# A change to a kernel

A Trainium2 kernel in raw Bass. Each change is traced through the code before it is run; then its result is given, and at the end why.

## The inputs

From the reference program:

~~~python
D_MODEL = 1024
BATCH = 1
SEQ = 1024
DEPTH = 2
CHUNK = 64
Q_BLOCK = 128
RMS_EPS = 1e-6
N_BUCKETS = 32
MAX_DISTANCE = 128
A_HEADS = 4
A_HEAD_DIM = 64
A_V_DIM = 2 * A_HEAD_DIM
A_WIDTH = A_HEADS * A_V_DIM
B_HEADS = 8
B_HEAD_DIM = 64
B_WIDTH = B_HEADS * B_HEAD_DIM
IDX_HEADS = 8
IDX_DIM = 64
TOPK_MAX = 256
BIAS_HEADS = A_HEADS + B_HEADS
L0_WIDTH = A_WIDTH + B_WIDTH
L0_SIZES = (A_HEADS * 2 * A_HEAD_DIM, A_HEADS * 2 * A_HEAD_DIM, A_WIDTH,
            B_WIDTH, B_HEAD_DIM, B_HEAD_DIM,
            IDX_HEADS * IDX_DIM, IDX_DIM, IDX_HEADS,
            L0_WIDTH)
L0_COLS = sum(L0_SIZES)
C_HEADS = 16
C_NOPE = 64
C_ROPE = 32
C_V = 64
Q_LORA = 384
KV_LORA = 256
C_WIDTH = C_HEADS * C_V
ROPE_THETA = 10000.0
L1_SIZES = (Q_LORA, KV_LORA, C_ROPE, C_WIDTH)
L1_COLS = sum(L1_SIZES)
N_EVEN = (DEPTH + 1) // 2
N_ODD = DEPTH // 2
DEPTH_2 = 1
HEAD_DIM = 64
MIX_WIDTH = D_MODEL
ATTN_WIDTH = MIX_WIDTH // 2
FOURIER_WIDTH = MIX_WIDTH - ATTN_WIDTH
Q_PER_KV = 4
def setup_inputs(seed=0):
    out = dict(first_inputs(seed))
    for name, value in second_inputs(seed + 1).items():
        if name != "x":
            out[name + "_2"] = value
    return out
def setup_inputs(seed=0):
    import zlib
    import numpy as np
    out = dict(_drawn_inputs(seed))
    spreads = {}
    factors = {'e_norm': 3.543,
     'e_lam_k1': 5.14,
     'e_lam_q2': 5.408,
     'e_subln': 7.591,
     'o_norm': 8.0,
     'o_q_norm': 8.0,
     'o_kv_norm': 8.0,
     'final_norm': 2.769,
     'rel_bias_2': 4.604,
     'b_ada_2': 3.554,
     'norm_mix_g_2': 8.0,
     'norm_ffn_g_2': 8.0,
     'b_fourier_2': 8.0,
     'q_norm_g_2': 8.0,
     'k_norm_g_2': 8.0,
     'sink_2': 8.0}
    for name, (base, spread) in spreads.items():
        noise = np.random.default_rng([zlib.crc32(name.encode()), seed]).standard_normal(out[name].shape)
        drawn = base * np.exp(spread * noise) if base else spread * noise
        out[name] = __import__('jax').numpy.asarray(drawn.astype(out[name].dtype))
    for name, factor in factors.items():
        out[name] = (out[name] * factor).astype(out[name].dtype)
    return out
~~~

## The kernel

This version passes the check below. Parts that the changes do not touch are left out, as marked.

~~~python
import math
from contextlib import ExitStack
import numpy as np
import concourse.bass as bass
from concourse import mybir
F32 = mybir.dt.float32
F32R = mybir.dt.float32r
I32 = mybir.dt.int32
U32 = mybir.dt.uint32
ALU = mybir.AluOpType
ACT = mybir.ActivationFunctionType
AX = mybir.AxisListType
P = 128
SEQ = 1024
D = 1024
NB = SEQ // P
KD = D // P
EPS = 1e-6
# ... lines 19 to 22 left out
A_HEADS, A_DIM, A_V = 4, 64, 128
B_HEADS, B_DIM = 8, 64
LAM_INIT = 0.8 - 0.6 * math.exp(-0.3 * 0)
C_HEADS, C_NOPE, C_ROPE, C_V = 16, 64, 32, 64
C_DIM = C_NOPE + C_ROPE
Q_LORA, KV_LORA = 384, 256
W_HEADS, W_KV, W_DIM = 8, 2, 64
EXPERTS, CAP, FF = 16, 128, 1024
REL_LEN, REL_ZERO = 512, 255
class Core:
    def __init__(self, nc, ctx):
        self.nc, self.ctx = nc, ctx
        self.scope = ctx
        self.taken = []
    def sb(self, name, shape, dtype=F32):
        return self.scope.enter_context(self.nc.sbuf_tensor(name, shape, dtype))
    def sem(self, name):
        self.taken.append(self.nc.alloc_semaphore(name=name))
        return self.taken[-1]
    def clear_semaphores(self):
        self.nc.clear_and_free_semaphores(self.taken)
        self.nc.all_engine_barrier()
        self.taken = []
# ... lines 46 to 51 left out
        self.sem, self.n, self.eng = core.sem(name), 0, None
# ... lines 53 to 58 left out
def rows(ap):
    return ap.rearrange("(k p) n -> p k n", p=P)
# ... lines 61 to 70 left out
        self.dot, self.ex, self.ready = k.sem("tb_dot"), k.sem("tb_exp"), k.sem("tb_rows")
        self.link = Chain(k, "tb_chain")
# ... lines 73 to 83 left out
        nc, ps = self.nc, self.t.ps
# ... lines 85 to 88 left out
        nc, link, ps, rows_ = self.nc, self.link, self.t.ps, self.t.bias_rows
        link.eng = e
# ... lines 91 to 95 left out
        nc, link = self.nc, self.link
# ... lines 97 to 106 left out
        nc, link, neg = self.nc, self.link, self.t.neglam
# ... lines 108 to 112 left out
    def __init__(self, k, tag, t, src, gain, hT, ndim=D, keep=None, mod=None, copy_d=None, pre_gain=None, banks=range(4), xbuf=None,
                 split=None, junk=None, whole=None):
        self.nc, self.t, self.src, self.gain, self.hT, self.ndim = k.nc, t, src, gain, hT, ndim
        self.mod, self.copy_d, self.pre_gain, self.keep, self.banks = mod, copy_d, pre_gain, keep, banks
        self.kc = ndim // P
        per = min(4, self.kc)
# ... lines 119 to 127 left out
        self.junk = k.sb(f"{tag}_junk", [P, ndim])[:] if junk is None else junk
        self.gcol = k.sb(f"{tag}_g", [P, self.kc])
        self.eps = k.sb(f"{tag}_eps", [P, 1])
        self.stat = k.sb(f"{tag}_stat", [P, 3, 2 * NB])
        self.g_in, self.eps_set = k.sem(f"{tag}_gin"), k.sem(f"{tag}_eps")
        self.squares = k.sem(f"{tag}_sq")
        self.root = k.sem(f"{tag}_root")
        self.scaled = k.sem(f"{tag}_scaled")
        self.turned, self.moved = k.sem(f"{tag}_turned"), k.sem(f"{tag}_moved")
        self.out = k.sems(f"{tag}_out", self.BUFS) if copy_d is not None else None
        self.link = Chain(k, f"{tag}_chain")
        self.n_roots = 0
        self.split, self.done, self.per = split, self.moved, self.NG
# ... lines 141 to 161 left out
        last = b - self.BUFS
# ... lines 163 to 170 left out
    def store(self, e):
        for b in range(NB):
            e.wait_ge(self.scaled if self.pre_gain is None else self.pre_done, b + 1)
            e.dma_start(self.copy_d[b * P:(b + 1) * P, :], self.X(b)).then_inc(self.out[b % self.BUFS], 16)
        for i in range(self.BUFS):
            e.wait_ge(self.out[i], 16 * len(range(i, NB, self.BUFS)))
# ... lines 177 to 183 left out
        self.nc.scalar.activation(self.junk, self.X(b), ACT.Square, accum_out=self.stat[:, 0, col]).then_inc(self.squares, 1)
# ... lines 185 to 196 left out
        for _ in self.dve_steps(e):
            pass
    def dve_steps(self, e):
        nc, link, t, stat = self.nc, self.link, self.t, self.stat
        link.eng = e
# ... lines 202 to 259 left out
        k.scope = scope
        norm = Norm(k, *args)
        block = scope.enter_context(k.nc.Block())
        @block.sync
        def _(e):
            norm.load_gains(e)
            if norm.keep is None:
                for b in range(NB):
                    norm.load(e, b)
        @block.gpsimd
        def _(e):
            if norm.copy_d is not None:
                norm.store(e)
        @block.scalar
        def _(e):
            for b in range(NB):
                norm.act(e, b)
        @block.vector
        def _(e):
            norm.dve(e)
        @block.tensor
        def _(e):
            for b in range(NB):
                norm.pe(e, b)
class Strip:
    def __init__(self, kind, n, loads, put, slot=None, tile=None, of=None):
        self.kind, self.n, self.loads, self.put, self.slot, self.tile, self.of = kind, n, loads, put, slot, tile, of
# ... lines 287 to 293 left out
    def __init__(self, k, tag, t, hT, kc, strips, wbuf, banks, norm=None, sequence=None):
        self.k, self.t, self.hT, self.kc, self.strips, self.w, self.banks = k, t, hT, kc, strips, wbuf, banks
        self.norm = norm
        self.w_in = k.sems(f"{tag}_win", len(wbuf))
        self.made = k.sem(f"{tag}_made")
        self.put = k.sem(f"{tag}_put")
        self.sequence = sequence or [(i, j) for i, s in enumerate(strips) for j in range(s.groups)]
        self.turn = {item: g for g, item in enumerate(self.sequence)}
# ... lines 302 to 315 left out
    def sp(self, e, after=()):
# ... lines 317 to 342 left out
        nc, hT = self.k.nc, self.hT
        s, w, g = self.strips[i], self.w[self.slot[i]], self.turn[i, j]
        bank = self.banks[g % len(self.banks)]
# ... lines 346 to 385 left out
        high = [k.sb(f"{tag}_wh{i}", [P, KD, n], F32R) for i, n in enumerate(wide)]
        Projection.__init__(self, k, tag, t, None, KD, strips, high, banks, norm)
        self.raw, self.high_at = raw, high_at
# ... lines 389 to 391 left out
        n, (_, ap) = self.strips[i].n, self.strips[i].loads[0]
# ... lines 393 to 427 left out
        bank = self.banks[g % len(self.banks)]
# ... lines 429 to 445 left out
def put_T(nc, dst, c0=0):
# ... lines 447 to 450 left out
def put_K(nc, dst, c0=0, c1=None):
# ... lines 452 to 469 left out
        self.ready = k.sem(f"{tag}_gready")
        self.stored = k.sems(f"{tag}_gst", 2)
# ... lines 472 to 493 left out
    def __init__(self, block, maps, values, chunk=None, joined=False, out=None, after=None):
        self.block, self.maps, self.values, self.chunk, self.joined = block, maps, values, chunk, joined
        self.out, self.after = out, after
# ... lines 497 to 502 left out
        self.n, self.bank, self.engine, self.moved, self.slot, self.used = n, 4 + n % 2, engine, moved, slot, used
class PairAttention:
    def __init__(self, k, tag, t, pairs, scale, tiled, lhs_out, w_out, w_in, gate_in, add_end, q_ready=None, mover=None,
                 gate=None, aside=None, heads=0, gain=None, gained=None, tiles={}):
        self.k, self.t, self.pairs, self.scale, self.tiled = k, t, pairs, scale, tiled
        self.lhs_out, self.w_out, self.w_in, self.gate_in, self.add_end = lhs_out, w_out, w_in, gate_in, add_end
        self.q_ready, self.gate, self.aside, self.heads, self.gain, self.gained = q_ready, gate, aside, heads, gain, gained
        self.per = len(pairs) // NB
        self.order = [pairs[i * self.per].block for i in range(NB)]
        mover = mover or (lambda side: "act")
        sb, sem = k.sb, k.sem
# ... lines 514 to 517 left out
        self.stat = sb(f"{tag}_stat", [P, 6, 8])
# ... lines 519 to 521 left out
        self.ready, self.turned, self.inverse = sem(f"{tag}_ready"), sem(f"{tag}_turned"), sem(f"{tag}_inverse")
# ... lines 523 to 526 left out
        self.made, self.y_half, self.y_done = sem(f"{tag}_out_made"), sem(f"{tag}_y_half"), sem(f"{tag}_y_done")
        self.y_stored = k.sems(f"{tag}_y_stored", 2)
# ... lines 529 to 531 left out
        self.link = Chain(k, f"{tag}_dve_chain")
# ... lines 533 to 565 left out
        n, at = divmod(u, self.per)
# ... lines 567 to 573 left out
        for u, side in heads:
# ... lines 575 to 581 left out
        for c, side, u in sorted(todo):
# ... lines 583 to 590 left out
        for side in pair.sides:
# ... lines 592 to 685 left out
    def move(self, e, engine, u, g):
        pair = self.pairs[u]
        n = pair.groups[g][1] * P
        for side in pair.sides:
# ... lines 690 to 695 left out
            dst, src = self.pT[x.slot][:, 0:n], self.t.ps[:, x.bank, 0:n]
# ... lines 697 to 700 left out
    def act_exp(self, e, u, side):
# ... lines 702 to 704 left out
        if u >= 2:
            e.wait_ge(self.turned, self.turned_by[u - 2])
        if m.sink is not None:
            nc.scalar.activation(self.stat[:, 4, s], m.sink, ACT.Exp, bias=self.stat[:, 1, s])
        nc.scalar.activation(self.p[2 * (u % 2) + side][:, 0:pair.width], self.S(u, side)[:, 0:pair.width], ACT.Exp,
                             bias=self.stat[:, 1, s], scale=self.scale,
                             accum_out=self.stat[:, 2, s]).then_inc(self.exped, 1)
    def act_y(self, e, pieces):
        nc, t = self.k.nc, self.t
        for n, h, c in pieces:
# ... lines 715 to 723 stand in the diff
                self.act_exp(e, nxt, 0)
            if cur:
                self.act_y(e, self.pieces(cur - 1))
# ... lines 727 to 733 left out
    def dve_top(self, e, u, side):
        nc, link, st, pair = self.k.nc, self.link, self.stat, self.pairs[u]
# ... lines 736 to 739 left out
        def add_max(c, tile):
            part = S[:, c:c + tile.shape[1]]
# ... lines 742 to 765 left out
        nc, link, st, pair = self.k.nc, self.link, self.stat, self.pairs[u]
# ... lines 767 to 781 left out
        both = slice(2 * u % 8, 2 * u % 8 + 2)
# ... lines 783 to 804 left out
        dst, r = self.mixT[n % 2][:, pair.chunk, :], self.scale_out[:]
# ... lines 806 to 811 left out
        self.link.eng = e
# ... lines 813 to 826 left out
    def load_gate(self, e, n, half, gateT_d):
        if n:
            if half == 0 and self.heads:
                e.wait_ge(self.moved["dve"], self.turns[self.per * (n - 1) + self.heads + 2, "mix"].moved)
            else:
                e.wait_ge(self.mixed, self.per * (n - 1) + self.per // 2 * (half + 1))
        c = slice(half * KD // 2, (half + 1) * KD // 2)
# ... lines 834 to 845 stand in the diff
def offset_bias(tensor_ap, heads, first, n):
    return bass.AP(tensor_ap.tensor, heads[0] * P * REL_LEN + REL_ZERO - first,
# ... lines 848 to 855 left out
def layer0(k, a, t):
    with ExitStack() as persist:
        k.scope = persist
# ... lines 859 to 866 left out
        bias = k.sb("l0_bias", [P, A_HEADS + B_HEADS, 2 * P])
# ... lines 868 to 874 left out
    k.scope = scope
# ... lines 876 to 901 left out
    logits, cut, used = k.sem("l0_logits"), k.sem("l0_relu"), k.sem("l0_relu_used")
    b_in, rel_out = k.sem("l0_bias_in"), k.sems("l0_rel_out", 2)
    link = Chain(k, "l0_dve")
# ... lines 905 to 908 left out
    first = [(KI, 1), (QI, 4), (QI, 5), (QI, 6), (QI, 7), (WI, 1)]
# ... lines 910 to 913 left out
    made = chosen = 0
# ... lines 915 to 927 left out
        block = s.enter_context(nc.Block())
# ... lines 929 to 948 left out
        def _(e):
            e.wait_ge(tables.ready, 2)
            e.wait_ge(pr.made, pr.turn[KA, 0] + 1)
            e.dma_start(t.rel1_d, t.bias_rows[0:12, :].unsqueeze(1).broadcast_to([12, P, REL_LEN])).then_inc(rel_out[0], 16)
            e.dma_start(t.rel2_d, t.bias_rows[32:40, :].unsqueeze(1).broadcast_to([8, P, REL_LEN])).then_inc(rel_out[1], 16)
            gate.pool(e)
            e.wait_ge(b_in, 16)
            nc.gpsimd.memset(bias[0:CHUNK, :, P + CHUNK:2 * P], NEG)
            e.wait_ge(rel_out[1], 16)
# ... lines 958 to 1079 left out
            def link(ins):
                nonlocal ops
                ops += 1
                ins.then_inc(done, 1)
                e.wait_ge(done, ops)
# ... lines 1085 to 1109 left out
        def add_end(e, n, y):
            e.wait_ge(x_in[n % 2], 16 * (n // 2 + 1))
            return nc.gpsimd.tensor_tensor(y[:], y[:], xb[n % 2][:], ALU.add)
# ... lines 1113 to 1133 left out
        def _(e):
            at.pe(e)
        @block.scalar
        def _(e):
            at.act(e)
        @block.vector
        def _(e):
            at.dve(e)
        @block.gpsimd
        def _(e):
            e.wait_ge(gain_in, 16)
            nc.gpsimd.tensor_scalar(subln[:], subln[:], 1.0 - LAM_INIT, None, ALU.mult).then_inc(gained, 1)
            for n in range(NB):
                norm_a(e, n)
                if n:
                    at.pool(e, n - 1)
            at.pool(e, NB - 1)
# ... lines 1151 to 1191 left out
        def _(e):
            nq.load_gains(e)
            nkv.load_gains(e)
            pr.sp(e, (1, 5))
            for c in range(KV_LORA // P):
                e.wait_ge(pr.lows, 2 * G1 + c + 1)
                for i in range(2):
                    e.dma_start(wkv[c][:, i, :].rearrange("p (h n) -> p h n", n=C_NOPE),
                                a["o_w_ukv"][0][c * P:(c + 1) * P, :].rearrange("p (h i n) -> p i h n", i=2, n=C_NOPE)[:, i]).then_inc(wkv_in, 16)
        @block.vector
        def _(e):
            for b in norm.dve_steps(e):
                if b == 1:
                    pr.dve_low(e, 0)
                if b == 5:
                    pr.dve_low(e, 1)
            pr.dve_low(e, G0)
            for b in nq.dve_steps(e):
                if b == 1:
                    pr.dve_low(e, G1)
            nkv.dve(e)
        @block.gpsimd
        def _(e):
            gate.pool(e)
        @block.tensor
        def _(e):
            for item in pr.order():
                if len(item) == 1:
                    norm.pe(e, item[0])
                else:
                    pr.pe_group(e, *item)
                    if item[0] == G0 and item[1]:
                        nq.pe(e, item[1] - 1)
                    elif item == (G1, 0):
                        nq.pe(e, NB - 1)
                    elif item[0] == G1:
                        nkv.pe(e, item[1] - 1)
            nkv.pe(e, NB - 1)
# ... lines 1230 to 1266 left out
        def _(e):
            e.dma_start(cos[:], a["c_cos"].rearrange("(b p) n -> p b n", p=P)).then_inc(rope_in, 16)
            e.dma_start(sin[:], a["c_sin"].rearrange("(b p) n -> p b n", p=P)).then_inc(rope_in, 16)
            e.dma_start(wq[:], rows(a["o_w_uq"][0])).then_inc(wq_in, 16)
            for b in range(NB):
                e.wait_ge(qmoved, 4 * (b + 1))
                e.dma_start(t.qT_d[b], qT[b % 2][:].rearrange("p h n -> p (h n)")).then_inc(stored[b % 2], 16)
            for i in range(2):
                e.wait_ge(stored[i], 16 * (NB // 2))
# ... lines 1276 to 1438 left out
def layer1_attend(k, a, t, kT, v, room, room1, room2, room3, room4):
    nc = k.nc
    with ExitStack() as scope:
# ... lines 1442 to 1467 left out
        def add_end(e, n, y):
            if n == 0:
                e.wait_ge(w_in, 16)
            e.wait_ge(x_in[n % 2], 16 * (n // 2 + 1))
            return nc.gpsimd.tensor_tensor(y[:], y[:], xb[n % 2][:], ALU.add)
# ... lines 1473 to 1503 left out
        def _(e):
            at.pe(e)
        @block.scalar
        def _(e):
            ada.act(e)
            at.act(e)
        @block.vector
        def _(e):
            at.dve(e)
            ada.dve(e)
        @block.gpsimd
        def _(e):
            ada.start(e)
            first = [ada.steps * sum(b + 5 for b in order[:n]) // sum(b + 5 for b in order) for n in range(NB + 1)]
            for n in range(NB):
                for i in range(first[n], first[n + 1]):
                    ada.step(e, i)
                if n:
                    at.pool(e, n - 1)
            at.pool(e, NB - 1)
class ModulationRows:
    NM = 6 * KD
    def __init__(self, k, t):
        self.nc, self.t = k.nc, t
        self.m_row = k.sb("mod_rows", [self.NM, P])
        self.turned, self.moved, self.out = (k.sem(f"mod_{n}") for n in ("turned", "moved", "out"))
    def pe(self):
        self.nc.tensor.transpose(self.t.ps[0:self.NM, 7, 0:P], self.t.mod[:], self.t.ident[:]).then_inc(self.turned, 1)
    def act(self, e):
        e.wait_ge(self.turned, 1)
        self.nc.scalar.activation(self.m_row[:], self.t.ps[0:self.NM, 7, 0:P], ACT.Copy).then_inc(self.moved, 1)
    def store(self, e):
        e.wait_ge(self.moved, 1)
# ... lines 1537 to 1548 stand in the diff
            hT = [k.sb(f"m_hT{part}", [P, KD, SEQ], F32R) for part in "hl"]
            raw = [k.sb(f"m_raw{i}", [P, KD // 2, 512]) for i in range(2)]
            norm = Norm(k, "nm", t, t.x2_d, a["norm_mix_g_2_col"], None, D, None,
                        (t.mod[:, KD:2 * KD], t.mod[:, 0:KD]), t.x3_d, a["final_norm"], split=hT, junk=ufT[:, 0, :],
                        whole=[ufT[:, i, :].rearrange("p (c n) -> p c n", n=P) for i in (1, 2)])
# ... lines 1554 to 1567 left out
            def _(e):
                pr.sp(e, (1, 5))
            @block.vector
            def _(e):
                for b in norm.dve_steps(e):
                    if b == 2:
                        pr.dve_low(e, 0)
                    if b == 6:
                        pr.dve_low(e, 1)
                pr.dve_low(e, 2)
            @block.gpsimd
            def _(e):
                total.store(e)
                norm.store(e)
                total.stored(e)
            @block.tensor
            def _(e):
                total.pe()
                e.wait_ge(total.moved, 1)
                pr.pe(e)
            @block.scalar
            def _(e):
                total.act(e)
                pr.act(e)
        k.scope = persist
        yfT = k.sb("m_yfT", [P, 4, SEQ])
# ... lines 1594 to 1600 stand in the diff
    QUARTER = SEQ // 4
    order = [2 * j + b for b in range(2) for j in range(4)]
    with ExitStack() as scope:
# ... lines 1604 to 1614 left out
        seq_in, small = k.sems("f_seq_in", 2), k.sem("f_small_in")
# ... lines 1616 to 1619 left out
        summed, mean, root, normed, turned, moved = (k.sem(f"f_{n}") for n in ("summed", "mean", "root", "normed", "turned", "moved"))
# ... lines 1621 to 1623 left out
        def _(e):
            e.dma_start(chan[:], a["c_chan"]).then_inc(small, 16)
            e.dma_start(wf[:].rearrange("c (g d) -> c g d", d=64), a["w_fourier_2"][0].rearrange("g c d -> c g d")).then_inc(small, 16)
            e.dma_start(bcol[:], a["b_fourier_2_col"]).then_inc(small, 16)
            for i in range(2):
                for g, n in ((gq, "q_norm_g_2"), (gk, "k_norm_g_2")):
                    e.dma_start(g[64 * i:64 * i + 64, :], a[n][0].unsqueeze(1), allow_slow_non_contiguous=True).then_inc(small, 16)
            for i, n in enumerate(("c_seq_cos", "c_seq_sin")):
                e.dma_start(seq[i][:].rearrange("p b r m -> p b (r m)"), rows(a[n])).then_inc(seq_in[i], 16)
        @block.gpsimd
        def _(e):
            nc.gpsimd.memset(bd[:].rearrange("p a b c -> p (a b c)"), 0.0).then_inc(zero, 1)
            e.wait_ge(zero, 1)
# ... lines 1637 to 1698 left out
        def _(e):
# ... lines 1700 to 1720 left out
            for b in range(NB):
                for x, n, at in ((qtok, W_HEADS, 0), (ktok, W_KV, W_HEADS)):
                    link(nc.vector.tensor_tensor(sq[:, 0:n * W_DIM], x[:, b, :], x[:, b, :], ALU.mult))
                    link(nc.vector.reduce_sum(ms[:, 0, b, at:at + n], sq[:, 0:n * W_DIM].rearrange("p (h d) -> p h d", d=W_DIM), AX.X))
            nc.vector.tensor_scalar(ms[:, 1, :, :], ms[:, 0, :, :], 1.0 / W_DIM, EPS, ALU.mult, ALU.add).then_inc(mean, 1)
            e.wait_ge(root, 1)
            link(nc.vector.reciprocal(ms[:, 3, :, :], ms[:, 2, :, :]))
            for b in range(NB):
                for x, n, at in ((qtok, W_HEADS, 0), (ktok, W_KV, W_HEADS)):
# ... lines 1730 to 1736 stand in the diff
        bias = k.sb("w_bias", [P, W_HEADS, 3 * P])
        wo = k.sb("w_wo", [P, KD, D])
        xb = [k.sb(f"w_xb{i}", [P, D]) for i in range(2)]
        g1 = k.sb("w_g1", [P, D])
        sink = k.sb("w_sink", [P, W_HEADS])
        w_in, b_in = k.sem("w_wo_in"), k.sem("w_bias_in")
        x_in = k.sems("w_x_in", 2)
        scaled = k.sem("w_scaled")
        pairs = []
        for b in range(NB):
# ... lines 1747 to 1749 left out
            for c in range(W_HEADS // 2):
# ... lines 1751 to 1756 left out
                pairs.append(Pair(b, maps, lambda j, side, k0=k0, kv=kv: v[:, k0 + j, kv * W_DIM:(kv + 1) * W_DIM], c))
        def add_end(e, b, y):
            nc.gpsimd.tensor_tensor(y[:], y[:], g1[:], ALU.mult).then_inc(scaled, 1)
            e.wait_ge(scaled, b + 1)
            e.wait_ge(x_in[b % 2], 16 * (b // 2 + 1))
# ... lines 1762 to 1768 stand in the diff
            e.dma_start(bias[:, :, :], offset_bias(t.rel2_d, range(8), P, 3 * P)).then_inc(b_in, 16)
            e.dma_start(sink[:], a["sink_2"].broadcast_to([P, W_HEADS])).then_inc(b_in, 16)
            e.dma_start(wo[:], rows(a["w_out_2"][0])).then_inc(w_in, 16)
            e.dma_start(g1[:], t.mod_d[2 * D:3 * D].unsqueeze(0).broadcast_to([P, D])).then_inc(w_in, 16)
            for b in range(NB):
                if b >= 2:
                    e.wait_ge(at.y_done, b - 1)
# ... lines 1776 to 1783 stand in the diff
        @block.scalar
        def _(e):
            e.wait_ge(b_in, 32)
            at.act(e)
        @block.vector
# ... lines 1789 to 1813 stand in the diff
    GATE, UP, DOWN = range(3)
    def __init__(self, k, a):
# ... lines 1816 to 1830 stand in the diff
        if m == self.GATE:
            return 6 * x - 2 if x else 0
        return 6 * x + 6 if x + 1 < EXPERTS else 6 * x + 4
# ... lines 1834 to 1840 stand in the diff
                if self.at(x, m) == n // 2 * 2:
                    self.load(e, n, m, x)
    def high(self, e, n):
        if n < self.N:
            i = n % self.SLOTS
            e.wait_ge(self.w_in[n % self.RAWS], 16 * (n // self.RAWS + 1))
# ... lines 1847 to 1940 stand in the diff
    w_used, w_split = weights.used, weights.split
    done = lambda x, m: weights.at(x, m) + 2
# ... lines 1943 to 1958 stand in the diff
        block = scope.enter_context(nc.Block())
# ... lines 1960 to 1966 stand in the diff
                    e.wait_ge(w_split, n - RAWS + 1)
                weights.load_at(e, n)
            with e.Fori(1, EXPERTS // 2 - 1) as pair:
                for n in range(12):
                    m = (DOWN, UP, GATE)[n // 2 % 3]
                    e.wait_ge(w_split, pair * 12 + (n - RAWS + 1))
                    weights.load(e, n, m, pair * 2 + (n // 6 + {DOWN: -1, UP: 0, GATE: 1}[m]))
            for n in range(weights.N - 12, weights.N):
                e.wait_ge(w_split, n - RAWS + 1)
# ... lines 1976 to 2054 left out
        def _(e):
            def rows_x(x):
                if x < EXPERTS:
                    if x:
                        e.wait_ge(xready, x)
                    for c in range(KD):
                        e.wait_ge(xturn, 2 * x + c // 4 + 1)
                        last = nc.scalar.activation(xf[:, c, :], ps[:, 4 + c // 4, (c % 4) * P:(c % 4 + 1) * P], ACT.Identity,
                                                    scale=gain[:, c:c + 1], bias=t.mod[:, 3 * KD + c:3 * KD + c + 1])
                    last.then_inc(xmoved, 1)
                    e.wait_ge(xmoved, x + 1)
                    if x >= 2:
                        e.wait_ge(w_used, done(x - 2, UP))
                    nc.scalar.activation(flat(xT[x % 2][0][:]), flat(xf[:]), ACT.Copy).then_inc(xhigh, 1)
            def first_of_h(x):
                if x < EXPERTS:
                    e.wait_ge(w_used, done(x, GATE))
# ... lines 2072 to 2078 stand in the diff
            first_of_h(0)
            for x in range(EXPERTS):
                weights.high(e, 6 * x + 5)
# ... lines 2082 to 2084 left out
                for i in range(2):
# ... lines 2086 to 2088 left out
                    nc.scalar.activation(flat(hT[0][:, 4 * i:4 * i + 4, :]), ps[:, 2 + i, :], ACT.Copy).then_inc(hhigh, 1)
# ... lines 2090 to 2094 left out
                weights.high(e, 6 * x + 10)
        @block.vector
        def _(e):
            def low_x(x):
                if x < EXPERTS:
# ... lines 2100 to 2107 stand in the diff
                weights.low(e, n)
            for x in range(EXPERTS):
                weights.low(e, 6 * x + 5)
# ... lines 2111 to 2114 left out
                nc.vector.tensor_tensor(h[:], h[:], ps[:, 2:4, :].rearrange("p a n -> p (a n)"), ALU.mult).then_inc(hready, 1)
                weights.low(e, 6 * x + 6)
                for i in range(2):
                    e.wait_ge(hhigh, 2 * x + i + 1)
                    part = slice(4 * i, 4 * i + 4)
# ... lines 2120 to 2149 left out
def constants():
# ... lines 2151 to 2161 left out
    turn = 2 * np.pi * (np.arange(64)[:, None] * np.arange(64)[None, :] % 64) / 64
# ... lines 2163 to 2166 left out
    turn = 2 * np.pi * (np.arange(SEQ // 4)[:, None] * freq[None, :] % SEQ) / SEQ
# ... lines 2168 to 2170 left out
def build_program(nc, a, out):
    with ExitStack() as ctx:
        k = Core(nc, ctx)
        t = shared(k)
        t.out = out
        layer0(k, a, t)
# ... lines 2177 to 2185 stand in the diff
        "b_fourier_2", "q_norm_g_2", "k_norm_g_2", "sink_2", "w_out_2", "w_router_2", "w_gate_2", "w_up_2", "w_down_2"]
def laid_out(inputs):
    arrays = {n: np.ascontiguousarray(inputs[n]) for n in _INS}
# ... lines 2189 to 2202 left out
~~~

## The check

Each version is built for the chip and then run in the instruction-level simulator with its race detector on. The run must end, and the outputs must be finite and agree with the reference within bounds. A version can fail by a data race, a semaphore race, a deadlock, NaN or inf, wrong values, a read of memory that it has not written, or a refusal by the build. The simulator fills memory that was never written with NaN and refuses most reads of bytes that still belong to an earlier tile. The race detector takes semaphore waits and drains, with what follows from them, as order. Queue order serves between TensorE's matmuls and transposes, except in the row-tile case below; on another engine it does not order a compute instruction's write after an earlier compute instruction's read, whatever the distance. It also counts as data races, when nothing orders them, two engines on one PSUM bank and 32-partition quadrant, reads included; two matmuls from different row tiles of one tiling mode into one bank and quadrant; and two Pool instructions in which different Q7 cores both read or both write the same 16 partitions, the cores being counted from each operand's start partition. A wait on an engine's compute instruction covers its earlier compute instructions. Most reads of SBUF or PSUM bytes last written under another tensor's name are refused, padding included.

## Change 1, to the kernel above

~~~diff
--- before.py
+++ after.py
@@ -715,9 +715,9 @@
             if c < KD - 1:
                 continue
             e.wait_ge(self.made, 2 * n + h + 1)
-            if n >= 2 and h == 0:
+            if n >= len(self.y) and h == 0:
                 e.wait_ge(self.y_stored[n % 2], 16 * (n // 2))
-            nc.scalar.activation(self.y[n % 2][:, h * 512:(h + 1) * 512], t.ps[:, 7, :], ACT.Copy).then_inc(self.y_half, 1)
+            nc.scalar.activation(self.y[n % len(self.y)][:, h * 512:(h + 1) * 512], t.ps[:, 7, :], ACT.Copy).then_inc(self.y_half, 1)
     def act(self, e):
         for _, nxt, cur in self.steps():
             if nxt is not None:
@@ -834,12 +834,12 @@
         e.dma_start(self.gate[:, c, :], gateT_d[self.order[n], :, c, :]).then_inc(self.gate_in[half], 16)
     def pool(self, e, n):
         e.wait_ge(self.y_half, 2 * (n + 1))
-        self.add_end(e, n, self.y[n % 2]).then_inc(self.y_done, 1)
+        self.add_end(e, n, self.y[n % len(self.y)]).then_inc(self.y_done, 1)
         e.wait_ge(self.y_done, n + 1)
     def store(self, e, n, dst):
         b = self.order[n]
         e.wait_ge(self.y_done, n + 1)
-        e.dma_start(dst[b * P:(b + 1) * P, :], self.y[n % 2][:]).then_inc(self.y_stored[n % 2], 16)
+        e.dma_start(dst[b * P:(b + 1) * P, :], self.y[n % len(self.y)][:]).then_inc(self.y_stored[n % 2], 16)
     def stored(self, e):
         for i in range(2):
             e.wait_ge(self.y_stored[i], 16 * (NB // 2))
@@ -1537,12 +1537,10 @@
         e.dma_start(self.t.mod_d.rearrange("(j p) -> j p", p=P), self.m_row[:]).then_inc(self.out, 16)
     def stored(self, e):
         e.wait_ge(self.out, 16)
-def mixing(k, a, t):
+def mixing(k, a, t, ufT, qtok):
     with ExitStack() as persist:
         k.scope = persist
         v = k.sb("m_v", [P, NB, W_KV * W_DIM])
-        ufT = k.sb("m_ufT", [P, 4, SEQ])
-        qtok = k.sb("m_q", [P, NB, W_HEADS * W_DIM])
         ktok = k.sb("m_k", [P, NB, W_KV * W_DIM])
         with ExitStack() as inner:
             k.scope = inner
@@ -1594,7 +1592,8 @@
         qT = k.sb("m_qT", [P, 4, SEQ])
         kk = k.sb("m_kk", [P, W_KV, SEQ])
         fourier_stage(k, a, t, ufT, yfT, qtok, ktok, qT, kk)
-        window_attend(k, a, t, yfT, qT, kk, v)
+        keep = [x[:].rearrange("p c n -> p (c n)")[:, i * D:(i + 1) * D] for x in (ufT, qtok) for i in range(4)]
+        return keep, window_attend(k, a, t, yfT, qT, kk, v, keep)
 def fourier_stage(k, a, t, ufT, yfT, qtok, ktok, qT, kk):
     nc, ps = k.nc, t.ps
     PAIRS = 4
@@ -1730,7 +1729,7 @@
                     view = x[:, b, :].rearrange("p (h d) -> p h d", d=W_DIM)
                     link(nc.vector.tensor_tensor(view, view, ms[:, 3, b, at:at + n].unsqueeze(2).broadcast_to([P, n, W_DIM]), ALU.mult))
             nc.vector.nop().then_inc(normed, 1)
-def window_attend(k, a, t, yfT, qT, kk, v):
+def window_attend(k, a, t, yfT, qT, kk, v, keep):
     nc = k.nc
     with ExitStack() as scope:
         k.scope = scope
@@ -1762,7 +1761,8 @@
             return nc.gpsimd.tensor_tensor(y[:], y[:], xb[b % 2][:], ALU.add)
         at = PairAttention(k, "a2", t, pairs, W_DIM ** -0.5, True,
                            lambda n, b, c: yfT[:, c, b * P:(b + 1) * P] if c < 4 else at.mixT[n % 2][:, c - 4, :], wo,
-                           (w_in, 32), None, add_end, mover=lambda side: "dve" if side else "act")
+                           (w_in, 32), None, add_end, mover=lambda side: "dve" if side else "act", tiles={"y": keep})
+        added = k.sem("w_added")
         block = scope.enter_context(nc.Block())
         @block.sync
         def _(e):
@@ -1776,8 +1776,8 @@
                 e.dma_start(xb[b % 2][:], t.x3_d[b * P:(b + 1) * P, :]).then_inc(x_in[b % 2], 16)
                 if b:
                     at.store(e, b - 1, t.out)
-            at.store(e, NB - 1, t.out)
-            at.stored(e)
+            e.wait_ge(added, 4)
+            e.dma_start(t.out[(NB - 1) * P:NB * P, :], keep[NB - 1]).then_inc(at.y_stored[(NB - 1) % 2], 16)
         @block.tensor
         def _(e):
             at.pe(e)
@@ -1789,25 +1789,31 @@
         def _(e):
             e.wait_ge(b_in, 32)
             at.dve(e)
+            b = NB - 1
+            e.wait_ge(w_in, 32)
+            e.wait_ge(x_in[b % 2], 16 * (b // 2 + 1))
+            for i in range(2):
+                c = slice(i * 512, i * 512 + 512)
+                e.wait_ge(at.y_half, 2 * b + i + 1)
+                nc.vector.tensor_tensor(keep[b][:, c], keep[b][:, c], g1[:, c], ALU.mult).then_inc(added, 1)
+                e.wait_ge(added, 2 * i + 1)
+                nc.vector.tensor_tensor(keep[b][:, c], keep[b][:, c], xb[b % 2][:, c], ALU.add).then_inc(added, 1)
         @block.gpsimd
         def _(e):
             e.wait_ge(w_in, 32)
-            for b in range(NB):
+            for b in range(NB - 1):
                 at.pool(e, b)
-def experts(k, a, t):
-    nc = k.nc
+        return at
+def experts(k, a, t, ufT, qtok, keep, at):
     with ExitStack() as persist:
         k.scope = persist
         weights = ExpertWeights(k, a)
         gate_w = k.sb("e_gate", [P, EXPERTS])
         token = k.sb("e_token", [P, EXPERTS], U32)
-        with ExitStack() as scope:
-            k.scope = scope
-            hT = k.sb("e_hT", [P, KD, SEQ])
-            norm_stage(k, "ne", t, t.out, a["norm_ffn_g_2_col"], hT, D, None,
-                       (t.mod[:, 4 * KD:5 * KD], t.mod[:, 3 * KD:4 * KD]), t.xn_d)
-            router_stage(k, a, t, hT, gate_w, token, weights)
-        expert_stage(k, a, t, gate_w, token, weights)
+        gain = k.sb("e_gain", [P, KD])
+        router_stage(k, a, t, keep, at, gate_w, token, gain, weights)
+        weights.raw.append(ufT[:].rearrange("p c n -> p (c n)").rearrange("p (k n) -> p k n", n=FF))
+        expert_stage(k, a, t, gate_w, token, gain, weights, qtok[:].rearrange("p c n -> p (c n)"))
 class ExpertWeights:
     SLOTS, RAWS = 3, 4
     HK = KD // 2
@@ -1816,15 +1822,13 @@
         self.nc = k.nc
         self.mats = [a["w_gate_2"][0], a["w_up_2"][0], a["w_down_2"][0]]
         self.N = 6 * EXPERTS
-        self.raw = [k.sb(f"x_raw{i}", [P, self.HK, FF]) for i in range(self.SLOTS)]
+        self.raw = [k.sb(f"x_raw{i}", [P, self.HK, FF])[:] for i in range(self.SLOTS)]
         self.k = k
         self.w = [[k.sb(f"x_w{i}{part}", [P, self.HK, FF], F32R) for part in "hl"] for i in range(self.SLOTS)]
         self.w_in = k.sems("x_w_in", self.RAWS)
         self.high_made = k.sem("x_w_high")
         self.split = k.sem("x_w_split")
         self.used = k.sem("x_w_used")
-    def last_raw(self):
-        self.raw.append(self.k.sb("x_raw3", [P, self.HK, FF]))
     def at(self, x, m):
         if m == self.UP:
             return 6 * x + 2
@@ -1834,7 +1838,7 @@
     def load(self, e, n, m, x):
         half = slice((n % 2) * self.HK * P, (n % 2 + 1) * self.HK * P)
         src = self.mats[m][x, half, :] if isinstance(x, int) else self.mats[m][bass.ds(x, 1), half, :].rearrange("a b c -> (a b) c")
-        e.dma_start(self.raw[n % self.RAWS][:], rows(src)).then_inc(self.w_in[n % self.RAWS], 16)
+        e.dma_start(self.raw[n % self.RAWS], rows(src)).then_inc(self.w_in[n % self.RAWS], 16)
     def load_at(self, e, n):
         for x in range(EXPERTS):
             for m in range(3):
@@ -1847,94 +1851,197 @@
             if n >= self.SLOTS:
                 e.wait_ge(self.used, n - self.SLOTS + 1)
             self.nc.scalar.activation(self.w[i][0][:].rearrange("p k n -> p (k n)"),
-                                      self.raw[n % self.RAWS][:].rearrange("p k n -> p (k n)"), ACT.Copy).then_inc(self.high_made, 1)
+                                      self.raw[n % self.RAWS].rearrange("p k n -> p (k n)"), ACT.Copy).then_inc(self.high_made, 1)
     def low(self, e, n):
         if n < self.N:
             i = n % self.SLOTS
             e.wait_ge(self.high_made, n + 1)
             high, rest = (x[:].rearrange("p k n -> p (k n)") for x in self.w[i])
-            self.nc.vector.tensor_tensor(rest, self.raw[n % self.RAWS][:].rearrange("p k n -> p (k n)"), high.bitcast(F32),
+            self.nc.vector.tensor_tensor(rest, self.raw[n % self.RAWS].rearrange("p k n -> p (k n)"), high.bitcast(F32),
                                          ALU.subtract).then_inc(self.split, 1)
-def router_stage(k, a, t, hT, gate_w, token, weights):
+def router_stage(k, a, t, keep, at, gate_w, token, gain, weights):
     nc, ps = k.nc, t.ps
-    E = EXPERTS
+    E, HALF = EXPERTS, NB // 2
     with ExitStack() as scope:
         k.scope = scope
         wr = k.sb("r_w", [P, KD, 32])
-        part = k.sb("r_part", [P, 2 * P])
-        aff = k.sb("r_aff", [P, NB, P])
+        wg = k.sb("r_wg", [P, KD, 32])
+        eps = k.sb("r_eps", [P, 1])
+        stat = k.sb("r_stat", [P, 3, NB])
+        junk = k.sb("r_junk", [P, D])
+        hT = [k.sb(f"r_hT{i}", [P, KD, P]) for i in range(2)]
+        const = k.sb("r_const", [P, 1])
+        sums = k.sb("r_sums", [P, E])
+        part = k.sb("r_part", [P, 2, P])
+        aff = k.sb("r_aff", [P, HALF, 64])
         s = k.sb("r_s", [P, 3, NB])
-        affT = k.sb("r_affT", [E, SEQ])
-        val = k.sb("r_val", [E, CAP])
-        idx = k.sb("r_idx", [E, CAP], U32)
-        idxf = k.sb("r_idxf", [E, CAP])
-        w_in, padded, made, kept, laid, sub, ex, soft, turned, chosen = (
-            k.sem(f"r_{n}") for n in ("w_in", "padded", "made", "kept", "laid", "sub", "exp", "soft", "turned", "chosen"))
+        affT = k.sb("r_affT", [48, SEQ // 2])
+        val = k.sb("r_val", [48, CAP])
+        idx = k.sb("r_idx", [48, CAP], U32)
+        flip = k.sb("r_flip", [48, 2, CAP])
+        other = k.sb("r_other", [P, 2 * E])
+        later = k.sb("r_later", [P, 2, E])
+        g_in, w_in, x_out = k.sem("r_g_in"), k.sem("r_w_in"), k.sem("r_x_out")
+        ready, squares, root, scaled = k.sem("r_ready"), k.sem("r_squares"), k.sem("r_root"), k.sem("r_scaled")
+        xturn, xmoved = k.sem("r_xturn"), [k.sem("r_dve_moved"), k.sem("r_act_moved")]
+        shifted, made, kept, laid = k.sem("r_shifted"), k.sem("r_made"), k.sem("r_kept"), k.sem("r_laid")
+        sub, ex, soft, turned, chosen, listed = (k.sem(f"r_{n}") for n in ("sub", "exp", "soft", "turned", "chosen", "listed"))
         link = Chain(k, "r_chain")
         block = scope.enter_context(nc.Block())
+        a_ = aff[:].rearrange("p j (i n) -> p (j i) n", n=32)[:, :, 0:E]
         per = lambda i: s[:, i, :].unsqueeze(2).broadcast_to([P, NB, E])
-        TOK = SEQ // 4
+        bank = lambda b, i: 4 + 2 * (b % 2) + i
+        logits = ps[:, 3, 0:NB * E].rearrange("p (b n) -> p b n", n=E)
         @block.sync
         def _(e):
             e.dma_start(wr[:, :, 0:E], rows(a["w_router_2"][0])).then_inc(w_in, 16)
+            e.dma_start(gain[:], a["norm_ffn_g_2_col"]).then_inc(g_in, 16)
             for n in range(weights.SLOTS):
                 weights.load_at(e, n)
+            at.stored(e)
+        @block.gpsimd
+        def _(e):
+            for b in range(NB):
+                e.wait_ge(scaled, b + 1)
+                e.dma_start(t.xn_d[b * P:(b + 1) * P, :], keep[b]).then_inc(x_out, 16)
+            e.wait_ge(x_out, 16 * NB)
         @block.tensor
         def _(e):
+            def turn(b):
+                e.wait_ge(scaled, b + 1)
+                for i in range(2):
+                    if b >= 2:
+                        e.wait_ge(xmoved[i], b - 1)
+                    for c in range(4):
+                        last = nc.tensor.transpose(ps[:, bank(b, i), c * P:(c + 1) * P], keep[b][:, (4 * i + c) * P:(4 * i + c + 1) * P], t.ident[:])
+                    last.then_inc(xturn, 1)
+            def route(b):
+                e.wait_ge(xmoved[0], b + 1)
+                e.wait_ge(xmoved[1], b + 1)
+                if b >= 2:
+                    e.wait_ge(kept, b - 1)
+                for i in range(2):
+                    for g in range(4):
+                        c = 4 * i + g
+                        last = nc.tensor.matmul(ps[32 * g:32 * g + 32, b % 2, 0:P], wg[:, c, :], hT[b % 2][:, c, :],
+                                                start=i == 0, stop=i == 1)
+                last.then_inc(made, 1)
+            def lay(b):
+                e.wait_ge(kept, b + 1)
+                at_ = 2 * (b % HALF) + b // HALF
+                nc.tensor.matmul(logits[:, at_, :], part[:, b % 2, :], sums[:], start=True, stop=True).then_inc(laid, 1)
+            turn(0)
             e.wait_ge(w_in, 16)
-            e.wait_ge(padded, 1)
+            e.wait_ge(ready, 1)
             for c in range(KD):
-                for j in range(4):
-                    last = nc.tensor.matmul(ps[32 * j:32 * j + 32, 0, 0:TOK], wr[:, c, :], hT[:, c, j * TOK:(j + 1) * TOK],
-                                            start=c == 0, stop=c == KD - 1)
-            last.then_inc(made, 1)
-            e.wait_ge(kept, 1)
+                last = nc.tensor.matmul(ps[0:32, 2, 0:1], wr[:, c, :], t.mod[:, 3 * KD + c:3 * KD + c + 1],
+                                        start=c == 0, stop=c == KD - 1)
+            last.then_inc(shifted, 1)
+            turn(1)
+            e.wait_ge(ready, 2)
+            for b in range(NB):
+                route(b)
+                if b + 2 < NB:
+                    turn(b + 2)
+                if b:
+                    lay(b - 1)
+            lay(NB - 1)
+            e.wait_ge(soft, 1)
+            for j in range(HALF):
+                last = nc.tensor.transpose(ps[0:64, 0, j * P:(j + 1) * P], aff[:, j, :], t.ident[:])
+            last.then_inc(turned, 1)
+            e.wait_ge(chosen, 1)
+            nc.tensor.transpose(ps[:, 3, 0:E], val[0:E, :], t.ident[0:E, 0:E])
+            nc.tensor.transpose(ps[:, 3, E:2 * E], flip[0:E, 1, :], t.ident[0:E, 0:E])
             for i in range(2):
-                last = nc.tensor.transpose(ps[:, 3, i * P:(i + 1) * P], part[:, i * P:(i + 1) * P], t.ident[:])
-            last.then_inc(laid, 1)
-            e.wait_ge(soft, 1)
+                last = nc.tensor.transpose(ps[:, 1, i * E:(i + 1) * E], flip[32:32 + E, i, :], t.ident[32:32 + E, 32:32 + E])
+            last.then_inc(listed, 1)
+        @block.scalar
+        def _(e):
+            def square(b):
+                nc.scalar.activation(junk[:], keep[b], ACT.Square, accum_out=stat[:, 0, b:b + 1]).then_inc(squares, 1)
+                e.wait_ge(squares, b + 1)
+                nc.scalar.activation(stat[:, 1, b:b + 1], stat[:, 0, b:b + 1], ACT.Sqrt, bias=eps[:], scale=1.0 / D).then_inc(root, 1)
+            e.wait_ge(ready, 1)
+            square(0)
+            square(1)
             for b in range(NB):
-                last = nc.tensor.transpose(ps[:, 1 + b // 4, (b % 4) * P:(b % 4 + 1) * P], aff[:, b, :], t.ident[:])
-            last.then_inc(turned, 1)
-            e.wait_ge(chosen, 2)
-            nc.tensor.transpose(ps[:, 3, 0:E], val[:], t.ident[0:E, 0:E])
-            nc.tensor.transpose(ps[:, 3, E:2 * E], idxf[:], t.ident[0:E, 0:E]).then_inc(turned, 1)
-        @block.scalar
-        def _(e):
+                if b + 2 < NB:
+                    square(b + 2)
+                e.wait_ge(xturn, 2 * b + 2)
+                if b >= 2:
+                    e.wait_ge(made, b - 1)
+                nc.scalar.activation(hT[b % 2][:, 4:8, :].rearrange("p c n -> p (c n)"), ps[:, bank(b, 1), :], ACT.Copy).then_inc(xmoved[1], 1)
+            nc.scalar.activation(junk[:, 0:1], eps[:], ACT.Exp)
             e.wait_ge(sub, 1)
-            nc.scalar.activation(aff[:, :, 0:E], aff[:, :, 0:E], ACT.Exp).then_inc(ex, 1)
+            nc.scalar.activation(a_, a_, ACT.Exp).then_inc(ex, 1)
             for n in range(weights.SLOTS):
                 weights.high(e, n)
         @block.vector
         def _(e):
             link.eng = e
-            nc.vector.memset(wr[:, :, E:32], 0.0).then_inc(padded, 1)
+            def scale(b):
+                e.wait_ge(root, b + 1)
+                link(nc.vector.reciprocal(stat[:, 2, b:b + 1], stat[:, 1, b:b + 1]))
+                nc.vector.tensor_scalar(keep[b], keep[b], stat[:, 2, b:b + 1], None, ALU.mult).then_inc(scaled, 1)
+            def keep_part(b):
+                e.wait_ge(made, b + 1)
+                if b >= 2:
+                    e.wait_ge(laid, b - 1)
+                nc.vector.tensor_scalar(part[:, b % 2, :], ps[:, b % 2, 0:P], const[:], None, ALU.add).then_inc(kept, 1)
+            nc.vector.memset(eps[:], EPS)
+            nc.vector.memset(wr[:, :, E:32], 0.0).then_inc(ready, 1)
+            link(nc.vector.memset(const[:], 0.0))
+            scale(0)
             link(nc.vector.memset(aff[:], 0.0))
-            e.wait_ge(made, 1)
-            nc.vector.tensor_copy(part[:], ps[:, 0, 0:TOK]).then_inc(kept, 1)
-            e.wait_ge(laid, 1)
-            a_ = aff[:, :, 0:E]
-            for i in range(2):
-                logits = ps[:, 3, i * P:(i + 1) * P].rearrange("p (j n) -> p j n", n=32)[:, :, 0:E]
-                link(nc.vector.tensor_copy(aff[:, i::2, 0:E], logits))
-            link(nc.vector.reduce_max(s[:, 0, :], a_, AX.X))
-            nc.vector.tensor_tensor(a_, a_, per(0), ALU.subtract).then_inc(sub, 1)
+            link(nc.vector.memset(wg[:], 0.0))
+            link(nc.vector.tensor_tensor(sums[:], t.ident[:, 0:E], t.ident[:, 32:32 + E], ALU.add))
+            for i in (64, 96):
+                link(nc.vector.tensor_tensor(sums[:], sums[:], t.ident[:, i:i + E], ALU.add))
+            scale(1)
+            e.wait_ge(g_in, 16)
+            link(nc.vector.scalar_tensor_tensor(gain[:], t.mod[:, 4 * KD:5 * KD], 1.0, gain[:], ALU.add, ALU.mult))
+            e.wait_ge(w_in, 16)
+            nc.vector.tensor_tensor(wg[:, :, 0:E], wr[:, :, 0:E], gain[:].unsqueeze(2).broadcast_to([P, KD, E]), ALU.mult).then_inc(ready, 1)
+            e.wait_ge(shifted, 1)
+            link(nc.vector.tensor_copy(const[0:E, :], ps[0:E, 2, 0:1]))
+            for b in range(NB):
+                if b + 2 < NB:
+                    scale(b + 2)
+                e.wait_ge(xturn, 2 * b + 1)
+                if b >= 2:
+                    e.wait_ge(made, b - 1)
+                nc.vector.tensor_copy(hT[b % 2][:, 0:4, :].rearrange("p c n -> p (c n)"), ps[:, bank(b, 0), :]).then_inc(xmoved[0], 1)
+                if b:
+                    keep_part(b - 1)
+            keep_part(NB - 1)
+            e.wait_ge(laid, NB)
+            link(nc.vector.reduce_max(s[:, 0, :], logits, AX.X))
+            nc.vector.tensor_tensor(a_, logits, per(0), ALU.subtract).then_inc(sub, 1)
             e.wait_ge(ex, 1)
             link(nc.vector.reduce_sum(s[:, 1, :], a_, AX.X))
             link(nc.vector.reciprocal(s[:, 2, :], s[:, 1, :]))
             nc.vector.tensor_tensor(a_, a_, per(2), ALU.mult).then_inc(soft, 1)
             e.wait_ge(turned, 1)
-            link(nc.vector.tensor_copy(affT[:], ps[0:E, 1:3, :].rearrange("p a n -> p (a n)")))
+            link(nc.vector.tensor_copy(affT[:], ps[0:48, 0, :]))
             for i in range(CAP // 8):
                 c = slice(8 * i, 8 * i + 8)
                 link(nc.vector.max(val[:, c], affT[:]))
                 link(nc.vector.max_index(idx[:, c], val[:, c], affT[:]))
                 link(nc.vector.match_replace(affT[:], val[:, c], affT[:], TAKEN))
-            nc.vector.tensor_copy(idxf[:], idx[:]).then_inc(chosen, 2)
-            e.wait_ge(turned, 2)
-            link(nc.vector.tensor_copy(gate_w[:], ps[:, 3, 0:E]))
-            link(nc.vector.tensor_copy(token[:], ps[:, 3, E:2 * E]))
-def expert_stage(k, a, t, gate_w, token, weights):
+            nc.vector.tensor_copy(flip[0:E, 1, :], idx[0:E, :])
+            nc.vector.tensor_copy(flip[32:48, 0, :], val[32:48, ::-1])
+            nc.vector.tensor_copy(flip[32:48, 1, :], idx[32:48, ::-1]).then_inc(chosen, 1)
+            e.wait_ge(listed, 1)
+            first, first_at = (ps[:, 3, i * E:(i + 1) * E] for i in range(2))
+            second, second_at = (other[:, i * E:(i + 1) * E] for i in range(2))
+            link(nc.vector.tensor_copy(other[:], ps[:, 1, 0:2 * E]))
+            nc.vector.tensor_tensor(gate_w[:], first, second, ALU.max)
+            nc.vector.tensor_tensor(later[:, 0, :], second, first, ALU.is_gt)
+            link(nc.vector.scalar_tensor_tensor(later[:, 1, :], second_at, float(SEQ // 2), first_at, ALU.add, ALU.subtract))
+            link(nc.vector.tensor_tensor(later[:, 1, :], later[:, 1, :], later[:, 0, :], ALU.mult))
+            link(nc.vector.tensor_tensor(token[:], later[:, 1, :], first_at, ALU.add))
+def expert_stage(k, a, t, gate_w, token, gain, weights, room):
     nc, ps = k.nc, t.ps
     HK, SLOTS, RAWS, w = weights.HK, weights.SLOTS, weights.RAWS, weights.w
     GATE, UP, DOWN = weights.GATE, weights.UP, weights.DOWN
@@ -1943,16 +2050,12 @@
     LAST = EXPERTS - 1
     with ExitStack() as scope:
         k.scope = scope
-        weights.last_raw()
-        xg = k.sb("x_g", [P, D])
-        xf = k.sb("x_f", [P, KD, P])
+        xg, h, yo = (room[:, i * D:(i + 1) * D] for i in range(3))
+        xf = room[:, 3 * D:4 * D].rearrange("p (c n) -> p c n", n=P)
         xT = [[k.sb(f"x_T{i}{part}", [P, KD, P], F32R) for part in "hl"] for i in range(2)]
-        h = k.sb("x_h", [P, FF])
         hT = [k.sb(f"x_hT{part}", [P, KD, P], F32R) for part in "hl"]
-        yo = k.sb("x_y", [P, D])
         g2 = k.sb("x_g2", [P, D])
-        gain = k.sb("x_gain", [P, KD])
-        small, gained, gathered, scattered = k.sem("x_small"), k.sem("x_gained"), k.sem("x_gathered"), k.sem("x_scattered")
+        small, gathered, scattered = k.sem("x_small"), k.sem("x_gathered"), k.sem("x_scattered")
         xturn, xmoved, xhigh, xready = k.sem("x_turned"), k.sem("x_moved"), k.sem("x_high"), k.sem("x_ready")
         silu, hready = k.sem("x_silud"), k.sem("x_hready")
         hturn, hhigh, hsplit, yready = k.sem("x_hturned"), k.sem("x_hhigh"), k.sem("x_hsplit"), k.sem("x_yready")
@@ -1960,7 +2063,6 @@
         flat = lambda ap: ap.rearrange("p k n -> p (k n)")
         @block.sync
         def _(e):
-            e.dma_start(gain[:], a["norm_ffn_g_2_col"]).then_inc(small, 16)
             e.dma_start(g2[:], t.mod_d[5 * D:6 * D].unsqueeze(0).broadcast_to([P, D])).then_inc(small, 16)
             for n in range(SLOTS, 12):
                 if n >= RAWS:
@@ -2072,7 +2174,6 @@
                     if x:
                         e.wait_ge(hturn, 2 * x)
                     nc.scalar.activation(h[:], ps[:, 0:2, :].rearrange("p a n -> p (a n)"), ACT.Silu).then_inc(silu, 1)
-            e.wait_ge(gained, 1)
             rows_x(0)
             weights.high(e, 3)
             weights.high(e, 4)
@@ -2100,8 +2201,7 @@
                     e.wait_ge(xhigh, x + 1)
                     nc.vector.tensor_tensor(flat(xT[x % 2][1][:]), flat(xf[:]), flat(xT[x % 2][0][:]).bitcast(F32),
                                             ALU.subtract).then_inc(xready, 1)
-            e.wait_ge(small, 32)
-            nc.vector.scalar_tensor_tensor(gain[:], t.mod[:, 4 * KD:5 * KD], 1.0, gain[:], ALU.add, ALU.mult).then_inc(gained, 1)
+            e.wait_ge(small, 16)
             weights.low(e, 0)
             low_x(0)
             for n in range(1, 5):
@@ -2177,9 +2277,11 @@
         k.clear_semaphores()
         layer1(k, a, t)
         k.clear_semaphores()
-        mixing(k, a, t)
-        k.clear_semaphores()
-        experts(k, a, t)
+        k.scope = ctx
+        ufT = k.sb("m_ufT", [P, 4, SEQ])
+        qtok = k.sb("m_q", [P, NB, W_HEADS * W_DIM])
+        keep, at = mixing(k, a, t, ufT, qtok)
+        experts(k, a, t, ufT, qtok, keep, at)
 _INS = ["x", "rel_bias", "e_norm", "e_w_in", "e_lam_q1", "e_lam_k1", "e_lam_q2", "e_lam_k2", "e_subln", "e_w_o",
         "o_norm", "o_w_in", "o_q_norm", "o_w_uq", "o_kv_norm", "o_w_ukv", "o_w_o", "final_norm", "c_2",
         "rel_bias_2", "w_ada_2", "b_ada_2", "norm_mix_g_2", "norm_ffn_g_2", "w_in_2", "w_fourier_2",
~~~

### Trace

1. Hunks in order.
- `act_y`, `pool`, `store`: the `y` index becomes `n % len(self.y)`; the `y_stored` wait applies only for `n >= len(self.y)`.
- `mixing`: `ufT` and `qtok` become arguments; `keep` is eight [P, 1024] views of them.
- `window_attend`: `tiles={"y": keep}`, new semaphore `added`; DVE finishes block 7; `at.stored(e)` leaves this block.
- `experts`: `norm_stage` is removed; `gain` persists; `ufT` becomes `raw[3]`, `qtok` becomes `room`.
- `ExpertWeights`: `raw` holds access patterns; `last_raw` goes.
- `router_stage`: rewritten with norm, transposes (banks 4 to 7), route (banks 0, 1), shift (bank 2), logits (bank 3) and a two-half top-k.
- `expert_stage`: `xg, h, yo, xf` are views of `room`; `gained` goes; `small` waits for 16.
- `build_program`: `ufT` and `qtok` are allocated in `ctx`; one `clear_semaphores` is removed.

2. `y` ring. Do callers with two buffers change? With `len(self.y) == 2` the expressions equal the old ones. With `keep` the length is 8, n runs 0 to 7, and no buffer is reused, so dropping the wait is sound. The line that reads `tiles` is left out. Each view is 4096 / 4 = 1024 columns, for `ufT` (4 × 1024) and `qtok` (8 × 512) alike.

3. Block 7. `added` runs 1, 2 for i = 0 and 3, 4 for i = 1. The waits `2 * i + 1` are 1 and 3, each covering the multiply before its add. `y_half` waits are 15 and 16; `x_in[1]` waits 16 × 4 = 64. The store follows `e.wait_ge(added, 4)`. `store(e, 6)` needs `y_done` 7, which Pool's seven trips give. `y_stored[1]` receives blocks 1, 3, 5, 7, total 64 = `16 * (NB // 2)`. All counts agree.

4. Stores that outlive the block. Stores 6 and 7 are now waited for only by `at.stored(e)` on the router's sync queue. Who overwrites their source? The store of block 7 reads `keep[7]`; `scale(b)` writes it in place: `nc.vector.tensor_scalar(keep[b], keep[b], stat[:, 2, b:b + 1], ...)`. Its waits are `root` and the `link` chain. `root` follows `squares`, which follows `ready`, a DVE memset. None of these reaches `y_stored`. `at.stored(e)` runs on sync, and no engine waits on sync afterwards in this block. The Trainium skill, DMA: Bandwidth & Descriptors, says that the completion semaphore is the ordering a kernel author has, and that data has landed only at the full increment. So the DMA read of `keep[7]` and the DVE write in `scale(7)` have no printed order.

5. Earlier stores. Does any wait cover stores 0 to 5? In `window_attend` the sync loop waits on `y_done` only, and step 2 removed the `act_y` wait on `y_stored`. Step 4 therefore understates the reach: all eight stores are waited for only at `at.stored(e)` in the router. `scale(0)` writes `keep[0]` after `root` 1, with the DMA read of `keep[0]` into `t.out` never waited on by DVE or by anything DVE waits on. Does the block boundary close it? Printed blocks of the passing code end with explicit waits on the semaphores of sync's DMAs (`stored`), which points to a boundary that does not wait for sync's DMAs. What the boundary does for DMAs in flight, the Trainium skill does not say. On the printed lines the write after read is open, first at `scale(0)`, and tightest in time at blocks 6 and 7.

6. Router prologue before `scale(0)`. ACT waits `ready` 1, from the second DVE memset, which covers `memset(eps)`. The `wr[:, :, E:32]` memset and the DMA into `wr[:, :, 0:E]` touch disjoint columns. `square(0)` and `square(1)` both write `junk`; between them stands `e.wait_ge(squares, b + 1)`, which orders them. `scale(0)` writes `keep[0]` after `root` 1, which covers the Square's read. Only the store's read remains uncovered.

7. Transposes. `bank(b, i)` gives 4, 5 for even b and 6, 7 for odd b. `turn(2)` waits `xmoved[i]` 1, the copies of block 0. DVE reads bank i = 0 after `xturn` 2b + 1; ACT reads i = 1 after 2b + 2. `hT[b % 2]` is rewritten after `made` b − 1: b = 2 waits route(0), b = 7 waits route(5). These close.

8. Route and lay. The four g groups are column tiles in separate quadrants of one bank, each with its own start at i = 0. route(2) reuses bank 0 after `kept` 1. `keep_part(2)` rewrites `part[:, 0]` after `laid` 1. `wg` is read after `ready` 2. `const` is zeroed on all partitions and filled on 0:16, so the shift enters once through `sums`. `lay` writes slots `at_` 0, 2, 4, 6, 1, 3, 5, 7 as single matmuls; a start clears bits and leaves data. DVE reads bank 3 only after `laid` 8. No cycle appears: `keep_part(b - 1)` needs `laid` b − 2, issued in PE trip b − 2, correction: `lay(b - 3)` gives that count and is issued in trip b − 2, and its own wait is `kept` b − 2.

9. Top-k. `aff[:, j, 0:16]` holds block j and `aff[:, j, 32:48]` block j + 4, so rows 0:16 of `affT` cover tokens 0 to 511 and rows 32:48 tokens 512 to 1023. The elementwise max of a descending list and a reversed list yields the top 128. `second_at + 512 - first_at`, times the flag, plus `first_at`, is the right index. The row-0 transposes use bank 3 and the row-32 ones bank 1, so row tiles do not share a bank. Bank 1's last reader is covered through `chosen`.

10. ACT neighbour. `activation(junk[:, 0:1], eps[:], ACT.Exp)` follows square(7), whose write is covered by `squares` 8.

11. Expert stage. `xn_d` stores end with `e.wait_ge(x_out, 16 * NB)`, so `keep` is free before `raw[3]` and `room` reuse it. `t.out` is complete after `at.stored(e)`. Views keep the names `m_ufT` and `m_q`. `small` gets one DMA, 16. The space total cannot be formed, and the semaphore count over two stages without a clear depends on lines left out.

12. Weighing. Counts, banks and index arithmetic close. The one open pair on the printed lines is the DMA read of `keep[b]` into `t.out` against the in-place `tensor_scalar` in `scale(b)`, unordered on every schedule unless the block boundary drains DMAs. A build refusal over space or semaphores would come earlier but has no printed support. The forecast is a data race on `keep`.

Verdict before the run: it fails with a data race (chance of passing: 30 in 100).

### Result

The version passed the check. It also gave the right result on a Trainium2 chip.

## Why change 1 passed

A near version failed with a data race:

~~~text
PsumBankConflict: PSUM bank conflict (core 0): PE WRITE(ps) and the earlier PE WRITE(ps) both use PSUM bank 3, partitions 0-31, and nothing orders them: the earlier instruction is PE instruction #6123 and engine PE is only synchronized with PE instructions through #6121. PSUM collision: two Tensor Engine matmuls from different row tiles (stationary operands at SBUF partitions 0 and 32, tiling mode 32x128) write the same PSUM bank quadrant (partitions 0-127 and 0-127) without ordering. The PE array runs different row tiles of one tiling mode concurrently; on trn2 this is NRT error 1004 (PSUM_COLLISION) at 4 or more fp32 columns per matmul and silently wrong sums at 1-2 columns.
[cut]
~~~

From that version to this one:

~~~diff
--- before.py
+++ after.py
@@ -1955,5 +1955,5 @@
             nc.tensor.transpose(ps[:, 3, E:2 * E], flip[0:E, 1, :], t.ident[0:E, 0:E])
             for i in range(2):
-                last = nc.tensor.transpose(ps[:, 3, (2 + i) * E:(3 + i) * E], flip[32:32 + E, i, :], t.ident[32:32 + E, 32:32 + E])
+                last = nc.tensor.transpose(ps[:, 1, i * E:(i + 1) * E], flip[32:32 + E, i, :], t.ident[32:32 + E, 32:32 + E])
             last.then_inc(listed, 1)
         @block.scalar
@@ -2036,5 +2036,5 @@
             first, first_at = (ps[:, 3, i * E:(i + 1) * E] for i in range(2))
             second, second_at = (other[:, i * E:(i + 1) * E] for i in range(2))
-            link(nc.vector.tensor_copy(other[:], ps[:, 3, 2 * E:4 * E]))
+            link(nc.vector.tensor_copy(other[:], ps[:, 1, 0:2 * E]))
             nc.vector.tensor_tensor(gate_w[:], first, second, ALU.max)
             nc.vector.tensor_tensor(later[:, 0, :], second, first, ALU.is_gt)
~~~

The sharpest spot is the end of the router's PE stream. Four transposes run back to back with no wait: two read partitions `0:E`, and two read `32:32 + E`. These are different row tiles. The message names stationary operands at partitions 0 and 32 writing bank 3, with #6123 beyond PE's sync point #6121. In the near version the second pair wrote `ps[:, 3, (2 + i) * E:(3 + i) * E]`, so disjoint columns did not help. The Trainium skill, PSUM, states the same rule: different row tiles may not use one bank at once. Here `ps[:, 1, i * E:(i + 1) * E]` separates them, and the copy into `other` follows to bank 1.

The other risk is `scale(b)` overwriting `keep[b]` while its store to `t.out` still reads it. Waits on later sync-queue DMAs likely close this:
- The `xb` load of block 7 is issued after stores 0 to 5, and DVE waits on `x_in[1]` for 64.
- The `wr` and `gain` loads are issued after stores 6 and 7, and DVE waits on `g_in` and `w_in` before `scale(2)`.

The Trainium skill, DMA: Bandwidth & Descriptors, says that within one queue of one DMA engine, when a later descriptor completes, an earlier one has finished reading, and 128-partition transfers use all 16 engines. A version without those waits: not run.

The trace in hindsight. Steps 4 and 5 went wrong. Step 4 said of `scale(7)`: "Its waits are `root` and the `link` chain." It assumed only waits inside `scale` count. DVE's stream has `e.wait_ge(g_in, 16)` and `e.wait_ge(w_in, 16)` before `scale(2)` to `scale(7)`, on DMAs issued on sync after stores 6 and 7.

Step 5 called store 0 "never waited on by DVE or by anything DVE waits on". It missed `e.wait_ge(x_in[b % 2], 16 * (b // 2 + 1))`, which step 3 had counted as 64; that load follows stores 0 to 5.

Step 4 cited the DMA page only in part. It left out that order after an earlier read, which carries over when both DMAs span all 16 engines. The run reported no race on `keep`; whether these waits or the block boundary supplied the order is not shown. Step 9 found the bank separation correctly, and step 12 counted banks among what closes. Step 6's "Only the store's read remains uncovered" and step 12's "one open pair", on which its forecast of a data race rests, repeat the error of steps 4 and 5.

To carry over. Before calling a store's source overwritten unordered, list every wait earlier in the writing engine's stream, including waits on later 128-partition DMAs from the same queue. When back-to-back PE transposes of one tiling mode start at different row tiles, such as partitions 0 and 32, check that they write different PSUM banks or quadrants, or that a wait or an explicit drain stands between them.
